# A change to a kernel

A Trainium2 kernel in raw Bass. Each change is traced through the code before it is run; then its result is given, and at the end why.

## The inputs

From the reference program:

~~~python
D_MODEL = 1024
BATCH = 1
SEQ = 512
DEPTH = 2
DEC_BATCH = 8
DEC_SEQ = 1
PAST_LEN = 4096
PAGE_SIZE = 128
F32 = jnp.float32
EPS = 1e-6
N_EVEN = (DEPTH + 1) // 2
N_ODD = DEPTH // 2
H_RET = 4
DK_RET = D_MODEL // 8
DV_RET = 2 * DK_RET
RET_CHUNK = 128
H_DIFF = 4
DH_DIFF = D_MODEL // 16
DV_DIFF = 2 * DH_DIFF
Q_BLOCK = 128
ROPE_THETA = 10000.0
RET_QK = H_RET * DK_RET
RET_V = H_RET * DV_RET
DIFF_QK = H_DIFF * 2 * DH_DIFF
DIFF_V = H_DIFF * DV_DIFF
EVEN_IN = 2 * RET_QK + 2 * RET_V + 2 * DIFF_QK + DIFF_V
EVEN_MIX = RET_V + DIFF_V
EVEN_SPLITS = (RET_QK, 2 * RET_QK, 2 * RET_QK + RET_V, 2 * RET_QK + 2 * RET_V,
               2 * RET_QK + 2 * RET_V + DIFF_QK, 2 * RET_QK + 2 * RET_V + 2 * DIFF_QK)
GMLP_E = 3 * D_MODEL
GMLP_GROUPS = 8
GMLP_CHUNK = 128
D_FF = 4 * D_MODEL
kernel_name = "hybrid_retention_diffattn_gmlp_decode_step"
~~~

The reference program's inputs, by name, type and shape:

~~~text
x_prompt: float32 [1, 512, 1024]
x_sample: float32 [8, 1, 1024]
state_ret: float32 [1, 8, 4, 128, 256]
cache_k: float32 [1, 320, 128, 4, 128]
cache_v: float32 [1, 320, 128, 4, 128]
page_table: int32 [8, 32]
rms_mix_g: float32 [2, 1024]
rms_ffn_g: float32 [2, 1024]
w_ffn_up: float32 [2, 1024, 4096]
w_ffn_down: float32 [2, 4096, 1024]
w_in_even: float32 [1, 1024, 4608]
w_out_even: float32 [1, 1536, 1024]
q_norm_g: float32 [1, 64]
k_norm_g: float32 [1, 64]
lam_q1: float32 [1, 64]
lam_k1: float32 [1, 64]
lam_q2: float32 [1, 64]
lam_k2: float32 [1, 64]
subln_g: float32 [1, 128]
w_in_odd: float32 [1, 1024, 6144]
ln_v_g: float32 [1, 3072]
ln_v_b: float32 [1, 3072]
w_s: float32 [1, 8, 128, 128]
b_s: float32 [1, 8, 128]
w_out_odd: float32 [1, 3072, 1024]
~~~

## The kernel

This version passes the check below. Parts that the changes do not touch are left out, as marked.

~~~python
import math
from contextlib import ExitStack
import concourse.bass as bass
import numpy as np
from concourse import mybir
DT = mybir.dt
F32, F32R, I32 = DT.float32, DT.float32r, DT.int32
ACT = mybir.ActivationFunctionType
ALU = mybir.AluOpType
AXX = mybir.AxisListType.X
P = 128
D = 1024
SEQ = 512
NS = 8
T = SEQ + NS
HALF = T // 2
KD = D // P
NT = SEQ // P
D_FF, E_G = 4096, 3072
PAST, PAGE = 4096, 128
NPAGES = PAST // PAGE
EPS = 1e-6
H = 4
DKR, DVR = 128, 256
DH = 64
# ... lines 26 to 28 left out
KC, CW = 4, 256
AHEAD = 3
N_IN, N_V = 18, 12
IN_COLS = ([3072 + CW * i for i in range(6)] + [CW * i for i in range(4)]
           + [c + CW * h for h in range(H) for c in (1024, 2048)])
PHASES = {}
def _phases():
    at = 0
# ... lines 37 to 40 left out
        PHASES[name] = (at, groups, macros)
# ... lines 42 to 46 left out
MID = ["up00", "up01", "u0", "u1", "up10", "up11"]
MID0 = {n: 2 * sum(PHASES[m][2] for m in MID[:i]) for i, n in enumerate(MID)}
GP = 2
# ... lines 50 to 56 stand in the diff
def kv_step(j):
    out = []
    if j < NG:
# ... lines 60 to 67 stand in the diff
        out.append(("soft3", j // GPS - 1))
    v = j - LAG
    if v >= 0:
# ... lines 71 to 76 stand in the diff
    for m in ROPED:
# ... lines 78 to 85 stand in the diff
        if 2 <= i < len(UNITS) + 2:
            after[at].append(("dB", i - 2))
        if 1 <= i < len(UNITS) + 1:
# ... lines 89 to 93 left out
    for h in range(H):
        line = [(11 + 2 * h, t) for t in range(NT + 1)] + [(12 + 2 * h, 0)]
        for i, at in enumerate(line):
            if i >= 2:
                after[at].append(("rC", h, i - 2))
            if 1 <= i < NT + 1:
                after[at].append(("rB", h, i - 1))
# ... lines 101 to 111 stand in the diff
    return after
AFTER = plan()
ORDER = [s for m in range(N_IN + 1) for t in range(NT + 1) for s in AFTER[m, t]]
TURN_FILL = {s: i for i, s in enumerate([s for s in ORDER if s[0] in ("turn", "dB")])}
OUT_FILL = {s: i for i, s in enumerate([s for s in ORDER if s[0] in ("qb", "snew", "dB", "rB", "pvT")])}
def constants():
    f = np.float32
    i = np.arange(P)
    ident = np.eye(P, dtype=f)
    causal = np.greater_equal(i[None, :], i[:, None]).astype(f)
# ... lines 122 to 128 stand in the diff
    g = np.array(GAMMA, np.float64)
    xi = np.ones((P, NT + 1, H))
# ... lines 131 to 141 stand in the diff
def wait(eng, sem, value):
    if isinstance(value, int) and value <= 0:
        return
    eng.wait_ge(sem, value)
# ... lines 146 to 163 left out
class Chain:
    def __init__(self, eng, sem):
        self.eng, self.sem, self.n = eng, sem, 0
    def __call__(self, ins):
        self.n += 1
        ins.then_inc(self.sem, 1)
        self.eng.wait_ge(self.sem, self.n)
class Chunk:
    def __init__(self, first, per, i, off):
        self.n = first + off + per * i
        self.slot = (first + off) % 4
        self.landed = 16 * ((first + off) // 2 + 1) + 8 * per * i
# ... lines 176 to 182 stand in the diff
            def __init__(self, start, end=None):
                self.at, self.end = (start + 31) & ~31, end or LIMIT
            def __call__(self, name, shape, dt=F32):
                tile = nc.alloc_sbuf_tensor_at(name, shape, dt, offset=self.at)
                self.at = (self.at + 4 * int(np.prod(shape[1:])) + 31) & ~31
                assert self.at <= self.end + 31, (name, self.at - self.end)
                return tile
        r = Region(nc.sbuf_base)
# ... lines 191 to 197 stand in the diff
        xg_hi = r("xg_hi", [P, KD, T], F32R)
        xg_lo = r("xg_lo", [P, KD, T], F32R)
        ones = r("ones", [P, P])
# ... lines 201 to 208 left out
        rstdB = r("rstdB", [P, T])
        sq = r("sq", [P, 2, T])
        sqsum = r("sqsum", [P, T])
# ... lines 212 to 224 stand in the diff
        rkn = r("rkn", [P, NT, 512])
        pq = r("pq", [P, 2, 512])
        aT = r("aT", [P, 512])
        over1 = r.at
        qT = r("qT", [P, H, SEQ])
        kT = r("kT", [P, H, SEQ])
        dvn = r("dvn", [P, NT, 512])
        over2 = r.at
# ... lines 233 to 244 stand in the diff
        vst = r("vst", [81, P])
        r = Region(over1, over2)
        ro = r("ro", [P, NT, 1024])
# ... lines 248 to 263 left out
        OTs, pn, zp, vTs, snw = (tiny[:, 64 * i:64 * i + 64] for i in range(5))
        rr = tiny[:, 320:340]
        mxm, nmx, zz, rz, rsd, mv = (tiny[:, 340 + 2 * i:342 + 2 * i] for i in range(6))
        dn4, so4, so4r = tiny[:, 352:356], tiny[0:NS, 356:360], tiny[0:NS, 360:364]
# ... lines 268 to 274 stand in the diff
        tmp2 = r("tmp2", [P, 2, T])
        bst5 = r("bst5", [P, 5, N_V, 6])
        sTs = r("sTs", [P, 24, NS])
# ... lines 278 to 291 left out
        wsr = r("wsr", [P, 8, P])
# ... lines 293 to 298 left out
        ps = ctx.enter_context(nc.psum_tensor("ps", [P, 8, 512], F32))
        NAT, PV, PAIR, TURN, OUT = (0, 1), (2, 3), (4, 5), 6, 7
# ... lines 301 to 304 left out
        def sem(name):
            return ctx.enter_context(nc.semaphore(name))
        const_loaded, x_loaded, vec_loaded, row_loaded, pt_loaded = (
            sem(n) for n in ("const_loaded", "x_loaded", "vec_loaded", "row_loaded", "pt_loaded"))
        raw_loaded = [sem(f"raw_loaded{i}") for i in range(2)]
        hi_made, lo_made, chunk_multiplied = sem("hi_made"), sem("lo_made"), sem("chunk_multiplied")
        xg_hi_made, xg_lo_made = sem("xg_hi_made"), sem("xg_lo_made")
        nat_ready, nat_read, acc_read = sem("nat_ready"), sem("nat_read"), sem("acc_read")
        sq_made, sq_summed = sem("sq_made"), sem("sq_summed")
        stat_ready, root_made, rstd_made = sem("stat_ready"), sem("root_made"), sem("rstd_made")
        mid_made, mid_hi_made, mid_lo_made, gelu_made = (
            sem(n) for n in ("mid_made", "mid_hi_made", "mid_lo_made", "gelu_made"))
        pro_turned, pro_copied, pro_root, pro_set = (sem(n) for n in ("pro_turned", "pro_copied", "pro_root", "pro_set"))
        lam_sums, lam_exps, lam_made = sem("lam_sums"), sem("lam_exps"), sem("lam_made")
        act_chain, dve_chain = sem("act_chain"), sem("dve_chain")
        turn_ready, turn_read, out_ready, out_read, pair_ready = (
            sem(n) for n in ("turn_ready", "turn_read", "out_ready", "out_read", "pair_ready"))
# ... lines 322 to 327 stand in the diff
        row_max, all_max, shifted, exped, o_copied, snew_rows = (
            sem(n) for n in ("row_max", "all_max", "shifted", "exped", "o_copied", "snew_rows"))
        d_max, d_exp, d_mixed, d_sq, d_ss, d_root, d_done = (
            sem(n) for n in ("d_max", "d_exp", "d_mixed", "d_sq", "d_ss", "d_root", "d_done"))
        r_masked, r_state, r_stats, r_root, r_done, ret_stored = (
            sem(n) for n in ("r_masked", "r_state", "r_stats", "r_root", "r_done", "ret_stored"))
        s_zeroed, s_turned, s_placed, k_masked, outer_ready, state_made, s_out = (
            sem(n) for n in ("s_zeroed", "s_turned", "s_placed", "k_masked", "outer_ready", "state_made", "s_out"))
        s0_loaded = [sem(f"s0_loaded{i}") for i in range(2)]
        s0_stored = [sem(f"s0_stored{i}") for i in range(2)]
        so_stats, so_root, so_done = sem("so_stats"), sem("so_root"), sem("so_done")
        f_z, f_squared, f_ss, f_root, f_done = (sem(n) for n in ("f_z", "f_squared", "f_ss", "f_root", "f_done"))
        mix_ready, mix_hi, mix_lo = sem("mix_ready"), sem("mix_hi"), sem("mix_lo")
# ... lines 341 to 343 left out
        ein_ready, ein_read, lnrow_used, gate_loaded, lnb_loaded = (
            sem(n) for n in ("ein_ready", "ein_read", "lnrow_used", "gate_loaded", "lnb_loaded"))
        y_turned, y_copied, stored = sem("y_turned"), sem("y_copied"), sem("stored")
        SCALE = float(DH) ** -0.5
# ... lines 348 to 357 left out
        def lo(dve, c):
            if isinstance(c.n, int) and c.n >= CHUNKS:
                return
            dve.wait_ge(hi_made, c.n + 1)
            dve.tensor_tensor(w_lo[:, c.slot], raw[:, c.slot % 2], w_hi[:, c.slot].bitcast(F32),
                              ALU.subtract).then_inc(lo_made, 1)
        def multiplied(name, mac):
            c0, groups, _ = PHASES[name]
# ... lines 366 to 368 left out
        def _(sp):
            sp.dma_start(cst[:, :], consts).then_inc(const_loaded, 16)
            for row, v in ((0, rms_mix_g), (16, rms_ffn_g), (32, ln_v_g), (56, ln_v_b), (80, subln_g)):
                n = int(np.prod(v.shape)) // P
                sp.dma_start(vst[row:row + n, :], v.rearrange("l (k p) -> (l k) p", p=P)).then_inc(vec_loaded, 16)
            sp.dma_start(xss[:, :], xs_dram).then_inc(x_loaded, 16)
            sp.dma_start(xst[:, :, :], x_prompt[0].rearrange("(t p) d -> p t d", p=P)).then_inc(x_loaded, 16)
            def chunk_in(c, w, g, at):
# ... lines 377 to 385 stand in the diff
                    for mm in range(per):
                        for g in range(groups):
                            chunk_in(Chunk(c0, groups * per, i, groups * mm + g), w, g, CW * per * i + CW * mm)
                repeat(sp, macros // per, step, first=1)
            def mlp(layer):
# ... lines 391 to 397 stand in the diff
                stream(f"u{h}", w_in_odd[0][:, 1536 * h:1536 * h + 1536], 2)
                stream(f"oo{h}", w_out_odd[0][1536 * h:1536 * h + 1536, :], 4)
            mlp(1)
# ... lines 401 to 408 stand in the diff
                sp.wait_ge(s0_stored[i], 16 * NS // 2)
        @block.gpsimd
        def _(pool):
            pool.memset(ones[:, :], 1.0).then_inc(pro_set, 1)
            pool.dma_start(ptb[:, :], page_table.rearrange("s n -> (s n)").unsqueeze(0)).then_inc(pt_loaded, 16)
            pool.dma_start(sug[:, :], subln_g[0].partition_broadcast(P)).then_inc(row_loaded, 16)
            for i, v in enumerate((q_norm_g, k_norm_g)):
# ... lines 416 to 439 stand in the diff
                if n == 0:
                    wait(pool, stat_ready, e - 1)
                    pool.tensor_copy(sqsum[:, :], sq[:, k % 2, :]).then_inc(sq_summed, 1)
                else:
                    pool.wait_ge(sq_summed, k)
                    pool.tensor_tensor(sqsum[:, :], sqsum[:, :], sq[:, k % 2, :], ALU.add).then_inc(sq_summed, 1)
# ... lines 446 to 465 left out
            def gate(half):
                name = f"u{half}"
                def make(b, n):
                    pool.wait_ge(gelu_made, n + (MID0[name] - MID0["u0"] + 1))
                    wait(pool, mid_lo_made, n + (MID0[name] - 1))
# ... lines 471 to 478 left out
            pool.wait_ge(ret_stored, 16 * H)
            for n in range(KD):
                add_square(1, n)
# ... lines 482 to 488 stand in the diff
                           ).then_inc(gate_loaded, 16)
            pool.dma_start(lnrow[:, :], ln_v_g[0].partition_broadcast(NS)).then_inc(gate_loaded, 16)
            pool.wait_ge(lnrow_used, 1)
# ... lines 492 to 498 left out
        def _(act):
# ... lines 500 to 519 left out
            act.activation(rootN, ssN, ACT.Sqrt, scale=1.0 / D, bias=EPS).then_inc(pro_root, 1)
            act.wait_ge(lam_sums, 1)
            act.activation(lamv[:, 2:4], lamv[:, 0:2], ACT.Exp).then_inc(lam_exps, 1)
            def evacuate(m, t):
# ... lines 524 to 529 left out
                func = ACT.Copy
                if m in ROPED:
                    i = ROPED.index(m)
# ... lines 533 to 539 stand in the diff
                    dst = dvn[:, t, cols] if t < NT else svs[:, cols]
                else:
                    h, gate = (m - 10) // 2, (m - 10) % 2
                    cols = slice(DVR * h, DVR * h + DVR)
                    if gate:
                        func = ACT.Silu
                        if t < NT:
                            wait(act, r_done, NT * (h - 1) + t + 1)
                        dst = sg[:, t, :] if t < NT else srg[:, cols]
                    else:
# ... lines 550 to 559 left out
                        dst = rv[:, 1 - h % 2, t, :] if t < NT else srv[:, cols]
                act.activation(dst, src, func, scale=rstdN[rows, t:t + 1]).then_inc(nat_read, 1)
            def act_step(step):
                kind, i = step[0], step[1] if len(step) > 1 else None
                if kind == "rope" and i < 4:
                    n = ROPED.index(i)
                    act.wait_ge(nat_read, 5 * (i + 1))
                    wait(act, roped, n)
                    act.activation(swp[:, :, :], stg[:, n % 3], ACT.Square).then_inc(rope_squared, 1)
                    act.wait_ge(rope_summed, n + 1)
                    act.activation(rr, rr, ACT.Sqrt, scale=1.0 / DH, bias=EPS).then_inc(rope_rooted, 1)
                elif kind == "turn":
                    hh = step[2]
                    act.wait_ge(turn_ready, TURN_FILL[step] + 1)
                    dst = {0: qT, 2: kT, 6: rqT, 8: rkT}[i & ~1][:, 2 * (i % 2) + hh, :]
                    act.activation(dst, ps[:, TURN, :], ACT.Copy).then_inc(turn_read, 1)
                    if i in (2, 3) and hh == 1:
# ... lines 577 to 583 stand in the diff
                elif kind == "qb":
                    wait(act, k_scored, GPS * (i - 1))
                    act.wait_ge(out_ready, OUT_FILL[step] + 1)
                    act.activation(Qb[:, i % 2, :], ps[:, OUT, :], ACT.Copy).then_inc(out_read, 1)
                elif kind == "snew":
                    act.wait_ge(out_ready, OUT_FILL[step] + 1)
# ... lines 590 to 601 stand in the diff
                    q = UNITS[i][0]
                    nk = P * (q + 1)
                    act.wait_ge(d_max, i + 1)
                    if i:
                        act.wait_ge(turn_ready, TURN_FILL["dB", i - 1] + 1)
                    for m in range(2):
                        e = act.activation(pq[:, m, 0:nk], ps[:, PAIR[m], 0:nk], ACT.Exp, bias=nmx[:, m:m + 1],
                                           scale=SCALE, accum_out=zz[:, m:m + 1])
# ... lines 610 to 724 left out
            c0, _, macros = PHASES["v"]
            def v_step(i):
                for mm in range(2):
# ... lines 728 to 732 left out
                    for t in range(NT + 1):
                        if t < NT:
                            act.wait_ge(nat_ready, NT * mac + (NT * N_IN + t + 1))
# ... lines 736 to 738 left out
                        dst = vn[:, t, span(CW * mac, CW)] if t < NT else vs[:, span(CW * mac, CW)]
                        act.activation(dst, ps[rows, t, 0:CW], ACT.Gelu, scale=rstdN[rows, t:t + 1]).then_inc(nat_read, 1)
# ... lines 741 to 744 left out
            act.wait_ge(R_ready, 1)
            act.activation(RB[:, 0:4, :], ps[:, 7, :].rearrange("p (g t) -> p g t", g=4), ACT.Copy)
# ... lines 747 to 753 stand in the diff
            mlp(1, 3, None)
            for k in range(KD):
# ... lines 756 to 758 left out
            for i in range(2):
                act.wait_ge(y_turned, KD + 1 + i)
                act.activation(yss[:, 512 * i:512 * i + 512], ps[0:NS, 4 + i, :], ACT.Copy).then_inc(y_copied, 1)
        @block.vector
        def _(dve):
# ... lines 764 to 785 left out
            def rope_step(m):
# ... lines 787 to 817 left out
                chain(dve.tensor_tensor(xa[:, :, 1, :], xa[:, :, 1, :], sa[:, :, 1, :], ALU.add))
                if not diff:
                    dec = (C["xi"] if m < 8 else C["kd"]).rearrange("p (t h) -> p t h", h=H)[:, :, 2 * (m % 2):2 * (m % 2) + 2]
# ... lines 821 to 826 stand in the diff
                dve.tensor_copy(row[:, cols], x[0:NS, NT, :]).then_inc(roped, 1)
            def dve_step(step):
                kind, i = step[0], step[1] if len(step) > 1 else None
                if kind == "rope":
# ... lines 831 to 865 stand in the diff
                    for m in range(2):
                        last = dve.tensor_reduce(mxm[:, m:m + 1], ps[:, PAIR[m], 0:nk], AXX, ALU.max)
                    chain(last)
                    wait(dve, d_exp, i)
                    dve.tensor_scalar(nmx, mxm, -SCALE, None, ALU.mult).then_inc(d_max, 1)
# ... lines 871 to 896 left out
                    dve.tensor_tensor(scm[:, :], ps[:, PAIR[0], 0:P], C["causal"], ALU.mult).then_inc(r_masked, 1)
# ... lines 898 to 907 left out
                elif kind == "rB":
                    c = NT * step[1] + step[2]
                    dve.wait_ge(out_ready, OUT_FILL[step] + 1)
                    dve.tensor_copy(onat[:, :], ps[:, OUT, 0:DVR]).then_inc(out_read, 1)
                    dve.wait_ge(out_read, OUT_FILL[step] + 1)
                    chain(dve.bn_stats(bst, onat[:, :]))
                    wait(dve, r_root, c)
                    dve.bn_aggr(mv, bst).then_inc(r_stats, 1)
                elif kind == "rC":
# ... lines 917 to 920 left out
                    out = ro[:, n, DVR * h:DVR * h + DVR]
                    chain(dve.tensor_scalar(out, onat[:, :], mv[:, 0:1], rsd[:, 1:2], ALU.subtract, ALU.mult))
# ... lines 923 to 935 stand in the diff
            def mask_keys(s):
                wait(dve, outer_ready, s - 1)
                dve.tensor_scalar(kmask[:, s % 2, :], srk, ident[0:NS, s:s + 1], None, ALU.mult).then_inc(k_masked, 1)
# ... lines 939 to 1019 left out
            def expand(name, gelu, e=None):
                c0, groups, macros = PHASES[name]
                def step(i):
                    for mm in range(2):
# ... lines 1024 to 1029 left out
                        for b in range(2):
                            n = 4 * i + 2 * mm + b
                            wait(dve, mid_made, n + (MID0[name] - 1))
# ... lines 1033 to 1038 left out
                repeat(dve, macros // 2, step, first=1)
            def mlp(layer, e, following):
                expand(f"up{layer}0", False, e)
# ... lines 1042 to 1047 stand in the diff
            def v_step(i):
                for mm in range(2):
                    splits(c0, 4, i, 2 * mm)
# ... lines 1051 to 1054 left out
                    for t in range(NT + 1):
                        dve.wait_ge(nat_read, 5 * mac + (5 * N_IN + t + 1))
# ... lines 1057 to 1072 left out
            dve.wait_ge(v_root, 1)
            chain(dve.reciprocal(lnr, lnr))
            for t in range(NT):
# ... lines 1076 to 1082 stand in the diff
            dve.wait_ge(R_copied, 1)
            def gate_block(c):
                g = c // 3
# ... lines 1086 to 1089 left out
                dve.scalar_tensor_tensor(blk, ps[:, 1 + c % 4, :].rearrange("p (t c) -> p t c", t=NT),
                                         vecs[:, LG + c:LG + c + 1], tb[:, c % 2, :].unsqueeze(1).broadcast_to([P, NT, P]),
                                         ALU.mult, ALU.add).then_inc(ein_read, 1)
# ... lines 1093 to 1106 left out
        def _(pe):
# ... lines 1108 to 1122 left out
            def natural(m_chunks, t, bank):
                tok = slice(P * t, P * t + (P if t < NT else NS))
                out = ps[0:P if t < NT else NS, bank, 0:CW]
                for g in range(2):
                    for k in range(KC):
                        kk, slot = KC * g + k, m_chunks[g].slot
# ... lines 1129 to 1136 left out
            def pe_step(step):
                kind, i = step[0], step[1] if len(step) > 1 else None
# ... lines 1139 to 1146 left out
                elif kind == "qb":
                    pe.wait_ge(roped, 2)
                    wait(pe, out_read, OUT_FILL[step])
                    pe.matmul(ps[:, OUT, :], ident[0:NS, i:i + 1].broadcast_to([NS, P]), sqs, start=True, stop=True
                              ).then_inc(out_ready, 1)
                elif kind == "snew":
                    pe.wait_ge(snew_rows, 1)
                    wait(pe, out_read, OUT_FILL[step])
                    pe.matmul(ps[:, OUT, 0:64], ones[0:NS, :], sexp, start=True, stop=True).then_inc(out_ready, 1)
# ... lines 1156 to 1174 stand in the diff
                    q, h = UNITS[i]
                    nk = P * (q + 1)
                    if i == 0:
                        pe.wait_ge(turn_read, TURN_FILL["turn", 3, 1] + 1)
                    wait(pe, d_exp, i)
                    for m in range(2):
                        rows, out = slice(DH * m, DH * m + DH), ps[:, PAIR[m], 0:nk]
                        pe.matmul(out, qT[rows, h, P * q:P * q + P], kT[rows, h, 0:nk], start=True, stop=False,
                                  skip_group_check=True)
                        last = pe.matmul(ps[:, PAIR[m], nk - P:nk], ident, C["hide"], start=False, stop=True,
                                         skip_group_check=True)
# ... lines 1186 to 1273 left out
            def wide(name, per, src_hi, src_lo, ready, counts, e=None, first=1):
                c0, groups, macros = PHASES[name]
                def step(i):
                    for mm in range(per):
                        s = mm % 2
                        wait(pe, acc_read, 2 * per * i + (BLOCK0[name] + 2 * mm - 2))
                        for g in range(groups):
# ... lines 1281 to 1283 left out
                            for blk in range(2):
                                for k in range(KC):
                                    for hf in range(2):
                                        tok = slice(HALF * hf, HALF * hf + HALF)
                                        out = ps[:, 4 * s + 2 * blk + hf, 0:HALF]
                                        kk, cols = KC * g + k, slice(P * blk, P * blk + P)
# ... lines 1290 to 1293 left out
                                        mm_ = pe.matmul(out, wl, xh, start=False, stop=kk == KC * groups - 1,
                                                        skip_group_check=True)
# ... lines 1296 to 1301 left out
            def squares(e):
                pe.wait_ge(sq_summed, KD * e)
                pe.wait_ge(acc_read, BLOCK0[{1: "up00", 2: "u0", 3: "up10"}[e]])
                if e == 2:
                    for t in range(NT + 1):
                        rows = P if t < NT else NS
                        pe.matmul(ps[0:rows, 5, t:t + 1], sqsum[:, P * t:P * t + rows], ones[:, 0:1], start=True, stop=True,
                                  skip_group_check=True)
# ... lines 1310 to 1320 left out
            c0, _, macros = PHASES["v"]
            def v_step(i):
                for mm in range(2):
                    mac = 2 * i + mm
                    cs = [Chunk(c0, 4, i, 2 * mm + g) for g in range(2)]
                    pe.wait_ge(lo_made, cs[1].n + 1)
                    for t in range(NT + 1):
                        if isinstance(mac, int) and mac == 0:
                            pe.wait_ge(xg_lo_made, KD * 3)
                            pe.wait_ge(acc_read, BLOCK0["u0"])
                        else:
                            pe.wait_ge(nat_read, 5 * mac + (5 * N_IN - 5 + t + 1))
                        natural(cs, t, t)
                        if isinstance(mac, int) and mac == 0 and t == 1:
# ... lines 1335 to 1341 stand in the diff
            pe.wait_ge(ws_masked, 1)
            pe.wait_ge(nat_read, 5 * (N_IN + N_V))
            for g in range(8):
# ... lines 1345 to 1348 left out
            for c in range(24):
                wait(pe, ein_read, c - 3)
# ... lines 1351 to 1355 left out
            for c in range(24):
                last = pe.matmul(ps[:, 5, NS * c:NS * c + NS], vs[:, P * c:P * c + P], dg[:, c // 3, :], start=True, stop=True,
                                 skip_group_check=True)
# ... lines 1359 to 1377 left out
_INS = ["x_prompt", "x_sample", "state_ret", "cache_k", "cache_v", "page_table", "rms_mix_g", "rms_ffn_g", "w_ffn_up",
        "w_ffn_down", "w_in_even", "w_out_even", "q_norm_g", "k_norm_g", "lam_q1", "lam_k1", "lam_q2", "lam_k2", "subln_g",
        "w_in_odd", "ln_v_g", "ln_v_b", "w_s", "b_s", "w_out_odd"]
# ... lines 1381 to 1387 stand in the diff
        arrays[f"in_{name}"] = a
# ... lines 1389 to 1394 stand in the diff
~~~

## The check

Each version is built for the chip and then run in the instruction-level simulator with its race detector on. The run must end, and the outputs must be finite and agree with the reference within bounds. A version can fail by a data race, a semaphore race, a deadlock, NaN or inf, wrong values, a read of memory that it has not written, or a refusal by the build. The simulator fills memory that was never written with NaN and refuses most reads of bytes that still belong to an earlier tile.

## Change 1, to the kernel above

~~~diff
--- before.py
+++ after.py
@@ -50,7 +50,7 @@
 GPS = NPAGES // GP
 NG = NS * GPS
 LAG = GPS + 2
-KSLOTS, VSLOTS = 2, 2
+KSLOTS, VSLOTS = 3, 3
 STEPS = NG + LAG
 ROPED = (0, 1, 2, 3, 6, 7, 8, 9)
 UNITS = [(q, h) for q in range(NT) for h in range(H)]
@@ -60,8 +60,8 @@
         out.append(("K", j))
         if (j + 1) % GPS == 0:
             out.append(("soft1", j // GPS))
-            if j // GPS + 2 < NS:
-                out.append(("qb", j // GPS + 2))
+        if j >= GPS and j % GPS == 4 and j // GPS + 1 < NS:
+            out.append(("qb", j // GPS + 1))
     if j >= GPS and j % GPS == 0 and j // GPS <= NS:
         out.append(("soft2", j // GPS - 1))
     if j >= GPS and j % GPS == 1 and j // GPS <= NS:
@@ -71,6 +71,8 @@
         out.append(("V", v))
         if (v + 1) % GPS == 0:
             out.append(("pvT", v // GPS))
+    if 0 <= v + 1 < NG:
+        out.append(("split", v + 1))
     return out
 def plan():
     after = {(m, t): [] for m in range(N_IN + 1) for t in range(NT + 1)}
@@ -78,8 +80,8 @@
         after[m + 1, 0].append(("rope", m))
         after[m + 2, 0].append(("turn", m, 0))
         after[m + 2, 1].append(("turn", m, 1))
-    after[3, 1].append(("qb", 0))
-    after[3, 2].append(("qb", 1))
+    after[2, 3].append(("qb", 0))
+    after[2, 4].append(("qb", 1))
     after[4, 1].append(("snew",))
     slots = [(m, t) for m in range(6, 11) for t in range(NT + 1)]
     for i, at in enumerate(slots):
@@ -101,11 +103,12 @@
             if i < NT:
                 after[at].append(("rA", h, i))
     step = 0
-    for m in range(4, N_IN):
+    for m in range(3, N_IN):
         for t in range(NT + 1):
             for _ in range(2):
-                after[m, t] += kv_step(step)
-                step += 1
+                if step < STEPS:
+                    after[m, t] += kv_step(step)
+                    step += 1
     while step < STEPS:
         after[N_IN, NT] += kv_step(step)
         step += 1
@@ -122,7 +125,7 @@
     hide = np.where(i[None, :] > i[:, None], f(-1e30), f(0)).astype(f)
     pos = np.concatenate([np.arange(SEQ), np.full(P, PAST)]).astype(f)
     def tables(d):
-        inv = (f(1.0) / np.power(f(10000.0), np.arange(0, d, 2, dtype=f) / f(d)).astype(f)).astype(f)
+        inv = (f(1.0) / np.power(10000.0, np.arange(0, d, 2) / d).astype(f)).astype(f)
         ang = (pos[:, None] * inv[None, :]).astype(f)
         return tuple(fn(ang).astype(f).reshape(NT + 1, P, d // 2).transpose(1, 0, 2).reshape(P, -1)
                      for fn in (np.cos, np.sin))
@@ -131,11 +134,12 @@
     kd = np.full((P, NT + 1, H), DKR ** -0.5)
     xi[:, :NT] = (g[None, :] ** (i[:, None] + 1.0))[:, None]
     kd[:, :NT] *= (g[None, :] ** -(i[:, None] + 1.0))[:, None]
-    parts = [ident, causal, hide, *tables(DKR), *tables(DH), xi.reshape(P, -1).astype(f), kd.reshape(P, -1).astype(f)]
+    fold = np.equal(i[:, None] % NS, np.arange(NS)[None, :]).astype(f)
+    parts = [ident, causal, hide, fold, *tables(DKR), *tables(DH), xi.reshape(P, -1).astype(f), kd.reshape(P, -1).astype(f)]
     return np.concatenate(parts, axis=1).astype(f)
 CONST_AT = {}
 NCONST = 0
-for _n, _w in (("ident", P), ("causal", P), ("hide", P), ("cosr", 5 * 64), ("sinr", 5 * 64), ("cosd", 5 * 32),
+for _n, _w in (("ident", P), ("causal", P), ("hide", P), ("fold", NS), ("cosr", 5 * 64), ("sinr", 5 * 64), ("cosd", 5 * 32),
                ("sind", 5 * 32), ("xi", 20), ("kd", 20)):
     CONST_AT[_n] = (NCONST, _w)
     NCONST += _w
@@ -176,7 +180,7 @@
 def build(nc, x_prompt, x_sample, state_ret, cache_k, cache_v, page_table, rms_mix_g, rms_ffn_g, w_ffn_up, w_ffn_down,
           w_in_even, w_out_even, q_norm_g, k_norm_g, lam_q1, lam_k1, lam_q2, lam_k2, subln_g, w_in_odd, ln_v_g,
           ln_v_b, w_s, b_s, w_out_odd, consts,
-          y_prompt, y_sample, ret_prompt, ret_sample, k_prompt, v_prompt, k_sample, v_sample, gv_sample):
+          y_prompt, y_sample, ret_prompt, ret_sample, k_prompt, v_prompt, k_sample, v_sample, gv_sample, x_kept):
     with ExitStack() as ctx:
         LIMIT = nc.sbuf_usable_end
         class Region:
@@ -191,7 +195,9 @@
         cst = r("cst", [P, NCONST])
         C = {n: cst[:, a:a + w] for n, (a, w) in CONST_AT.items()}
         ident = C["ident"]
+        x_at = r.at
         xT = r("xT", [P, KD, T])
+        x_end = r.at
         raw = r("raw", [P, 2, KC, CW])
         w_hi = r("w_hi", [P, 4, KC, CW], F32R)
         w_lo = r("w_lo", [P, 4, KC, CW], F32R)
@@ -212,13 +218,15 @@
         base = r.at
         r = Region(shared, base)
         swp = r("swp", [P, 5, CW])
-        osb = r("osb", [NS, 512])
+        osb = r("osb", [2 * NS, 512])
         gqk = r("gqk", [P, 2, DH])
         sug = r("sug", [P, P])
         r = Region(base)
-        kbuf = r("kbuf", [P, KSLOTS, GP, 512])
-        vbuf = r("vbuf", [P, VSLOTS, GP, 512])
-        Sc = r("Sc", [P, 3, NPAGES + 1, 8])
+        vat = r.at + (KSLOTS - 1) * GP * 2048
+        kbuf = [r(f"kbuf{i}", [P, GP, 512]) for i in range(KSLOTS - 1)]
+        vbuf = [r(f"vbuf{i}", [P, GP, 512]) for i in range(VSLOTS - 1)]
+        Sc = r("Sc", [P, 2, NPAGES + 1, 8])
+        Ps = r("Ps", [P, 2, NPAGES, 2 * NS], F32R)
         Qb = r("Qb", [P, 2, 512])
         rqT = r("rqT", [P, H, SEQ])
         rkT = r("rkT", [P, H, SEQ])
@@ -233,12 +241,21 @@
         stg = r("stg", [P, 3, 5, CW])
         r.at = over2 + 4 * 4096
         end2 = r.at
-        smp = r("smp", [NS, 5, 512])
-        sqs, sks, svs, srq, srk = (smp[:, i, :] for i in range(5))
-        tiny = r("tiny", [P, 560])
+        smp = r("smp", [NS, 4, 512])
+        sqs, sks, svs, srq = (smp[:, i, :] for i in range(4))
+        srk = sks
+        tiny = r("tiny", [P, 490])
         doN = r("doN", [P, NT, 512])
         srg = r("srg", [NS, 1024])
         ptb = r("ptb", [1, NS * NPAGES], I32)
+        r = Region(x_at, x_end)
+        kbuf.append(r(f"kbuf{KSLOTS - 1}", [P, GP, 512]))
+        vbuf.append(r(f"vbuf{VSLOTS - 1}", [P, GP, 512]))
+        v_hi = r("v_hi", [P, 2, GP, 512], F32R)
+        r = Region(vat)
+        v_lo = [r(f"v_lo{i}", [P, GP, 512], F32R) for i in range(VSLOTS - 1)]
+        r = Region(x_at + GP * 2048, x_end)
+        v_lo.append(r(f"v_lo{VSLOTS - 1}", [P, GP, 512], F32R))
         r = Region(over1, over2)
         xst = r("xst", [P, NT, D])
         xss = r("xss", [NS, D])
@@ -268,7 +285,7 @@
         bst, bso, mvo = tiny[:, 364:370], tiny[0:NS, 370:394], tiny[0:NS, 394:402]
         mx8, mxa = tiny[:, 402:410], tiny[:, 410:418]
         snat, sexp = tiny[0:NS, 418:426], tiny[0:NS, 426:490]
-        zi = tiny[:, 490:554]
+        zi = tiny[:, 426:490]
         fo, fq, fr = snw[:, 0:32], snw[:, 32:64], zp[:, 0:32]
         r = Region(base)
         tmp1 = r("tmp1", [P, 2, T])
@@ -322,6 +339,8 @@
         k_loaded = [sem(f"k_loaded{i}") for i in range(KSLOTS)]
         v_loaded = [sem(f"v_loaded{i}") for i in range(VSLOTS)]
         k_scored, v_used = sem("k_scored"), sem("v_used")
+        v_hi_made, v_lo_made, p_hi_made, p_lo_made = (sem(n) for n in ("v_hi_made", "v_lo_made", "p_hi_made", "p_lo_made"))
+        x_saved, x_back = sem("x_saved"), sem("x_back")
         rope_squared, rope_summed, rope_rooted, roped = (
             sem(n) for n in ("rope_squared", "rope_summed", "rope_rooted", "roped"))
         k_stored, v_stored = sem("k_stored"), sem("v_stored")
@@ -377,9 +396,50 @@
                 wait(sp, lo_made, c.n - 1)
                 rows = w.rearrange("(g k p) n -> g p k n", k=KC, p=P)[g]
                 sp.dma_start(raw[:, c.slot % 2], rows[:, :, span(at, CW)]).then_inc(raw_loaded[c.slot % 2], 16)
-            for m, col in enumerate(IN_COLS):
-                for g in range(2):
-                    chunk_in(Chunk(0, 0, 0, 2 * m + g), w_in_even[0], g, col)
+            def page(dst, cache, s, n, done):
+                at = s * NPAGES + n
+                pg = sp.value_load(ptb[0:1, at:at + 1], min_val=0, max_val=cache.shape[1] - 1)
+                sp.dma_start(dst, cache[0][bass.ds(pg, 1)].rearrange("a t h d -> (a t) (h d)")).then_inc(done, 16)
+            def keys_in(j):
+                wait(sp, k_scored, j - KSLOTS + 1)
+                for i in range(GP):
+                    page(kbuf[j % KSLOTS][:, i, :], cache_k, j // GPS, GP * (j % GPS) + i, k_loaded[j % KSLOTS])
+            def values_in(v):
+                wait(sp, v_used, v - VSLOTS + 1)
+                for i in range(GP):
+                    page(vbuf[v % VSLOTS][:, i, :], cache_v, v // GPS, GP * (v % GPS) + i, v_loaded[v % VSLOTS])
+            def in_chunk(c):
+                if c < 2 * N_IN:
+                    chunk_in(Chunk(0, 0, 0, c), w_in_even[0], c % 2, IN_COLS[c // 2])
+                elif c < PHASES["up00"][0]:
+                    m, g = divmod(c - 2 * N_IN, 3)
+                    chunk_in(Chunk(0, 0, 0, c), w_out_even[0], g, CW * m)
+            for c in range(AHEAD + 2):
+                in_chunk(c)
+            sp.wait_ge(pro_copied, 10)
+            sp.dma_start(x_kept, xT[:, :, :]).then_inc(x_saved, 16)
+            sp.wait_ge(pt_loaded, 16)
+            for j in range(KSLOTS - 1):
+                keys_in(j)
+            sp.wait_ge(xg_lo_made, KD)
+            sp.wait_ge(x_saved, 16)
+            keys_in(KSLOTS - 1)
+            for v in range(VSLOTS):
+                values_in(v)
+            for m in range(N_IN + 1):
+                if m < N_IN:
+                    in_chunk(2 * m + AHEAD + 2)
+                for t in range(NT + 1):
+                    for step in AFTER[m, t]:
+                        if step[0] == "K" and step[1] + KSLOTS < NG:
+                            keys_in(step[1] + KSLOTS)
+                        if step[0] == "V" and step[1] + VSLOTS < NG:
+                            values_in(step[1] + VSLOTS)
+                if m < N_IN:
+                    in_chunk(2 * m + AHEAD + 3)
+            sp.wait_ge(v_used, NG)
+            sp.wait_ge(k_scored, NG)
+            sp.dma_start(xT[:, :, :], x_kept).then_inc(x_back, 16)
             def stream(name, w, per):
                 c0, groups, macros = PHASES[name]
                 def step(i):
@@ -391,7 +451,8 @@
                 for h in range(2):
                     stream(f"up{layer}{h}", w_ffn_up[layer][:, 2048 * h:2048 * h + 2048], 2)
                     stream(f"dn{layer}{h}", w_ffn_down[layer][2048 * h:2048 * h + 2048, :], 2)
-            stream("oe", w_out_even[0], 4)
+            for c in range(2 * N_IN + AHEAD + 2, PHASES["up00"][0]):
+                in_chunk(c)
             mlp(0)
             stream("v", w_in_odd[0][:, E_G:2 * E_G], 2)
             for h in range(2):
@@ -401,8 +462,8 @@
             sp.wait_ge(y_copied, 10)
             sp.dma_start(y_prompt[0].rearrange("(t p) d -> p t d", p=P), yst[:, :, :]).then_inc(stored, 16)
             sp.dma_start(y_sample.rearrange("s l d -> s (l d)"), yss[:, :]).then_inc(stored, 16)
-            sp.wait_ge(stored, 16 * 5)
-            sp.wait_ge(k_stored, 32)
+            sp.wait_ge(stored, 16 * 4)
+            sp.wait_ge(k_stored, 48)
             sp.wait_ge(v_stored, 16)
             sp.wait_ge(ret_stored, 16 * H)
             for i in range(2):
@@ -416,24 +477,21 @@
                 pool.dma_start(gqk[:, i, :], v[0].partition_broadcast(P)).then_inc(row_loaded, 16)
             for i, v in enumerate((lam_q1, lam_q2, lam_k1, lam_k2)):
                 pool.dma_start(pq[:, 0, DH * i:DH * i + DH], v[0].partition_broadcast(P)).then_inc(row_loaded, 16)
-            pool.wait_ge(pt_loaded, 16)
-            def page(dst, cache, s, n, done):
-                at = s * NPAGES + n
-                pg = pool.value_load(ptb[0:1, at:at + 1], min_val=0, max_val=cache.shape[1] - 1)
-                pool.dma_start(dst, cache[0][bass.ds(pg, 1)].rearrange("a t h d -> (a t) (h d)")).then_inc(done, 16)
-            for j in range(STEPS):
-                if j < NG:
-                    wait(pool, k_scored, j - KSLOTS + 1)
-                    for i in range(GP):
-                        page(kbuf[:, j % KSLOTS, i, :], cache_k, j // GPS, GP * (j % GPS) + i, k_loaded[j % KSLOTS])
-                if j >= GPS and j % GPS == 0 and j // GPS <= NS:
-                    pool.wait_ge(row_max, j // GPS)
-                    pool.partition_all_reduce(mxa, mx8, P, bass.bass_isa.ReduceOp.max).then_inc(all_max, 1)
-                v = j - LAG + 1
-                if 0 <= v < NG:
-                    wait(pool, v_used, v - VSLOTS + 1)
-                    for i in range(GP):
-                        page(vbuf[:, v % VSLOTS, i, :], cache_v, v // GPS, GP * (v % GPS) + i, v_loaded[v % VSLOTS])
+            pool.wait_ge(lo_made, AHEAD)
+            for m in range(N_IN + 1):
+                if m < N_IN:
+                    lo(pool, Chunk(0, 0, 0, 2 * m + AHEAD))
+                for t in range(NT + 1):
+                    for kind, i, *_ in [s + (0,) for s in AFTER[m, t]]:
+                        if kind == "soft1":
+                            pool.wait_ge(row_max, i + 1)
+                            pool.partition_all_reduce(mxa, mx8, P, bass.bass_isa.ReduceOp.max).then_inc(all_max, 1)
+                        elif kind == "split":
+                            pool.wait_ge(v_hi_made, i + 1)
+                            pool.tensor_tensor(v_lo[i % VSLOTS][:, :, :], vbuf[i % VSLOTS][:, :, :],
+                                               v_hi[:, i % 2].bitcast(F32), ALU.subtract).then_inc(v_lo_made, 1)
+                if m < N_IN:
+                    lo(pool, Chunk(0, 0, 0, 2 * m + 1 + AHEAD))
             def add_square(e, n):
                 k = KD * (e - 1) + n
                 pool.wait_ge(sq_made, k + 1)
@@ -482,7 +540,8 @@
             mlp(0)
             for n in range(KD):
                 add_square(2, n)
-            pool.dma_start(wsr[:, :, :], w_s[0].rearrange("g t s -> t g s")).then_inc(gate_loaded, 16)
+            for g in (0, 4):
+                pool.dma_start(wsr[:, g:g + 4, :], w_s[0, g:g + 4].rearrange("g t s -> t g s")).then_inc(gate_loaded, 16)
             pool.dma_start(bsB[:, :, :].rearrange("p g t -> p (g t)"),
                            b_s[0].rearrange("g t -> (g t)").partition_broadcast(P)).then_inc(gate_loaded, 16)
             pool.dma_start(w00[:, :], w_s[0][:, 0, 0].partition_broadcast(NS), allow_slow_non_contiguous=True
@@ -533,7 +592,7 @@
                     if t == 0 and i >= 3:
                         act.wait_ge(turn_ready, TURN_FILL["turn", ROPED[i - 3], 1] + 1)
                         if ROPED[i - 3] in (2, 3):
-                            act.wait_ge(k_stored, 32)
+                            act.wait_ge(k_stored, 48)
                     dst = stg[rows, i % 3, t, :]
                 elif m in (4, 5):
                     cols = slice(CW * (m - 4), CW * (m - 4) + CW)
@@ -577,7 +636,7 @@
                         act.dma_start(k_prompt[0, 0].rearrange("(t p) h d -> p t (h d)", p=P)[:, :, CW * (i - 2):CW * (i - 1)],
                                       stg[:, i % 3, 0:NT, :]).then_inc(k_stored, 16)
                     if i == 3 and hh == 1:
-                        act.dma_start(k_sample[0].rearrange("s l h d -> s (l h d)"), sks).then_inc(stored, 16)
+                        act.dma_start(k_sample[0].rearrange("s l h d -> s (l h d)"), sks).then_inc(k_stored, 16)
                     if i == 6 and hh == 0:
                         act.dma_start(v_prompt[0, 0].rearrange("(t p) h d -> p t (h d)", p=P), dvn[:, :, :]).then_inc(v_stored, 16)
                         act.dma_start(v_sample[0].rearrange("s l h d -> s (l h d)"), svs).then_inc(stored, 16)
@@ -590,12 +649,20 @@
                     act.activation(snw, ps[:, OUT, 0:64], ACT.Copy).then_inc(out_read, 1)
                 elif kind == "soft2":
                     act.wait_ge(shifted, i + 1)
-                    act.activation(Sc[:, i % 3], Sc[:, i % 3], ACT.Exp, scale=SCALE).then_inc(exped, 1)
+                    act.activation(Sc[:, i % 2], Sc[:, i % 2], ACT.Exp, scale=SCALE).then_inc(exped, 1)
+                elif kind == "soft3":
+                    act.wait_ge(exped, i + 1)
+                    wait(act, v_used, GPS * (i - 1))
+                    act.activation(Ps[:, i % 2, :, 0:NS], Sc[:, i % 2, 0:NPAGES, :], ACT.Copy).then_inc(p_hi_made, 1)
+                elif kind == "split":
+                    act.wait_ge(v_loaded[i % VSLOTS], 16 * GP * (i // VSLOTS + 1))
+                    wait(act, v_used, i - 1)
+                    act.activation(v_hi[:, i % 2], vbuf[i % VSLOTS][:, :, :], ACT.Copy).then_inc(v_hi_made, 1)
                 elif kind == "pvT":
                     act.wait_ge(v_used, GPS * (i + 1))
                     if i:
                         act.wait_ge(out_ready, OUT_FILL["pvT", i - 1] + 1)
-                    act.activation(osb[:, :], ps[0:NS, PV[i % 2], :], ACT.Copy).then_inc(o_copied, 1)
+                    act.activation(osb[:, :], ps[0:2 * NS, PV[i % 2], :], ACT.Copy).then_inc(o_copied, 1)
                     act.wait_ge(out_ready, OUT_FILL[step] + 1)
                     act.activation(OTs[:, 8 * i:8 * i + 8], ps[:, OUT, 0:8], ACT.Copy).then_inc(out_read, 1)
                 elif kind == "dE":
@@ -747,7 +814,7 @@
             act.activation(RB[:, 4:8, :], ps[:, 0, :].rearrange("p (g t) -> p g t", g=4), ACT.Copy).then_inc(R_copied, 1)
             act.wait_ge(vs_done, 1)
             act.dma_start(gv_sample[0].rearrange("s l e -> s (l e)"), vs[:, :]).then_inc(stored, 16)
-            act.wait_ge(stored, 48)
+            act.wait_ge(stored, 32)
             for h in range(2):
                 expand(f"u{h}", True, g_hi)
                 project(f"oo{h}", 4, 3 if h else None)
@@ -821,6 +888,8 @@
                     x4 = x.rearrange("p t (h c) -> p t h c", h=2)
                     chain(dve.tensor_tensor(x4, x4, dec.unsqueeze(3).broadcast_to([P, 5, 2, DKR]), ALU.mult))
                 cols = slice(CW * (m % 2), CW * (m % 2) + CW)
+                if m == 8:
+                    dve.wait_ge(k_stored, 48)
                 if m >= 8:
                     dve.tensor_copy(rkn[:, :, cols], x[:, 0:NT, :])
                 row = {0: sqs, 2: sks, 6: srq, 8: srk}[m & ~1]
@@ -831,35 +900,38 @@
                     rope_step(i)
                 elif kind == "snew":
                     dve.wait_ge(roped, 4)
-                    chain(dve.tensor_tensor(osb[:, :], sqs, sks, ALU.mult))
-                    chain(dve.tensor_reduce(snat, osb[:, :].rearrange("p (a b) -> p a b", b=DH), AXX, ALU.add))
+                    chain(dve.tensor_tensor(osb[0:NS, :], sqs, sks, ALU.mult))
+                    chain(dve.tensor_reduce(snat, osb[0:NS, :].rearrange("p (a b) -> p a b", b=DH), AXX, ALU.add))
                     dve.tensor_tensor(sexp.rearrange("p (s c) -> p s c", s=NS), snat.unsqueeze(1).broadcast_to([NS, NS, 8]),
                                       ident[0:NS, 0:NS].unsqueeze(2).broadcast_to([NS, NS, 8]), ALU.mult).then_inc(snew_rows, 1)
                 elif kind == "K":
                     s, g, slot = i // GPS, i % GPS, i % KSLOTS
                     if g == 0:
                         dve.wait_ge(out_read, OUT_FILL["qb", s] + 1)
-                        wait(dve, v_used, GPS * (s - 2))
+                        wait(dve, p_lo_made, s - 1)
                     dve.wait_ge(k_loaded[slot], 16 * GP * (i // KSLOTS + 1))
-                    kk = kbuf[:, slot]
+                    kk = kbuf[slot][:, :, :]
                     chain(dve.tensor_tensor(kk, kk, Qb[:, s % 2, :].unsqueeze(1).broadcast_to([P, GP, 512]), ALU.mult))
-                    dve.tensor_reduce(Sc[:, s % 3, GP * g:GP * g + GP, :].rearrange("p a b -> p (a b)"),
+                    dve.tensor_reduce(Sc[:, s % 2, GP * g:GP * g + GP, :].rearrange("p a b -> p (a b)"),
                                       kk.rearrange("p a (b c) -> p (a b) c", c=DH), AXX, ALU.add).then_inc(k_scored, 1)
                 elif kind == "soft1":
                     dve.wait_ge(k_scored, GPS * (i + 1))
                     dve.wait_ge(out_read, OUT_FILL["snew",] + 1)
-                    chain(dve.tensor_copy(Sc[:, i % 3, NPAGES, :], snw[:, 8 * i:8 * i + 8]))
+                    chain(dve.tensor_copy(Sc[:, i % 2, NPAGES, :], snw[:, 8 * i:8 * i + 8]))
                     wait(dve, all_max, i)
-                    dve.tensor_reduce(mx8, Sc[:, i % 3].rearrange("p n c -> p c n"), AXX, ALU.max).then_inc(row_max, 1)
+                    dve.tensor_reduce(mx8, Sc[:, i % 2].rearrange("p n c -> p c n"), AXX, ALU.max).then_inc(row_max, 1)
                 elif kind == "soft2":
                     dve.wait_ge(all_max, i + 1)
-                    dve.tensor_tensor(Sc[:, i % 3], Sc[:, i % 3], mxa.unsqueeze(1).broadcast_to([P, NPAGES + 1, 8]),
+                    dve.tensor_tensor(Sc[:, i % 2], Sc[:, i % 2], mxa.unsqueeze(1).broadcast_to([P, NPAGES + 1, 8]),
                                       ALU.subtract).then_inc(shifted, 1)
                 elif kind == "soft3":
                     dve.wait_ge(exped, i + 1)
-                    dve.tensor_copy(pn[:, 8 * i:8 * i + 8], Sc[:, i % 3, NPAGES, :])
-                    chain(dve.tensor_reduce(zp[:, 8 * i:8 * i + 8], Sc[:, i % 3, 0:NPAGES, :].rearrange("p n c -> p c n"),
-                                            AXX, ALU.add))
+                    dve.tensor_copy(pn[:, 8 * i:8 * i + 8], Sc[:, i % 2, NPAGES, :])
+                    dve.tensor_reduce(zp[:, 8 * i:8 * i + 8], Sc[:, i % 2, 0:NPAGES, :].rearrange("p n c -> p c n"),
+                                      AXX, ALU.add)
+                    dve.wait_ge(p_hi_made, i + 1)
+                    dve.tensor_tensor(Ps[:, i % 2, :, NS:2 * NS], Sc[:, i % 2, 0:NPAGES, :],
+                                      Ps[:, i % 2, :, 0:NS].bitcast(F32), ALU.subtract).then_inc(p_lo_made, 1)
                 elif kind == "dA":
                     nk = P * (UNITS[i][0] + 1)
                     dve.wait_ge(pair_ready, i + 1)
@@ -923,13 +995,9 @@
                     dve.wait_ge(nat_read, 5 * (11 + 2 * h) + n + 1)
                     dve.tensor_tensor(out, out, sg[:, n, :], ALU.mult).then_inc(r_done, 1)
             for m in range(N_IN + 1):
-                if m < N_IN:
-                    lo(dve, Chunk(0, 0, 0, 2 * m + AHEAD))
                 for t in range(NT + 1):
                     for step in AFTER[m, t]:
                         dve_step(step)
-                if m < N_IN:
-                    lo(dve, Chunk(0, 0, 0, 2 * m + 1 + AHEAD))
             dve.wait_ge(v_used, NG)
             dve.wait_ge(r_done, NT * H)
             dve.memset(qTm[:, :, :], 0.0).then_inc(s_zeroed, 1)
@@ -1042,6 +1110,8 @@
                 project(f"dn{layer}0", 2)
                 expand(f"up{layer}1", False)
                 project(f"dn{layer}1", 2, following)
+            dve.wait_ge(lo_made, 2 * N_IN + AHEAD)
+            dve.wait_ge(x_back, 16)
             project("oe", 4, 1)
             mlp(0, 1, 2)
             c0, _, macros = PHASES["v"]
@@ -1076,7 +1146,7 @@
                 dve.tensor_scalar(vn[:, t, :], vn[:, t, :], mvN[:, 2 * t:2 * t + 1], lnr[:, t:t + 1], ALU.subtract, ALU.mult
                                   ).then_inc(v_normed, 1)
             chain(dve.tensor_scalar(vs[:, :], vs[:, :], mvN[0:NS, 8:9], lnr[0:NS, 4:5], ALU.subtract, ALU.mult))
-            dve.wait_ge(gate_loaded, 16 * 4)
+            dve.wait_ge(gate_loaded, 16 * 5)
             dve.tensor_tensor(vs[:, :], vs[:, :], lnrow[:, :], ALU.mult).then_inc(lnrow_used, 1)
             chain(dve.tensor_tensor(dg[:, :, :], ident[0:NS, 0:NS].unsqueeze(1).broadcast_to([NS, 8, NS]),
                                     w00[:, :].unsqueeze(2).broadcast_to([NS, 8, NS]), ALU.mult))
@@ -1156,19 +1226,21 @@
                 elif kind == "V":
                     s, g, slot = i // GPS, i % GPS, i % VSLOTS
                     if g == 0:
-                        pe.wait_ge(exped, s + 1)
+                        pe.wait_ge(p_lo_made, s + 1)
                         wait(pe, o_copied, s - 1)
-                    pe.wait_ge(v_loaded[slot], 16 * GP * (i // VSLOTS + 1))
+                    pe.wait_ge(v_lo_made, i + 1)
                     for p in range(GP):
                         n = GP * g + p
-                        last = pe.matmul(ps[0:NS, PV[s % 2], :], Sc[:, s % 3, n, :], vbuf[:, slot, p, :],
-                                         start=n == 0, stop=n == NPAGES - 1)
+                        out, pp = ps[0:2 * NS, PV[s % 2], :], Ps[:, s % 2, n, :]
+                        pe.matmul(out, pp, v_hi[:, i % 2, p, :], start=n == 0, stop=False, skip_group_check=True)
+                        last = pe.matmul(out, pp, v_lo[slot][:, p, :], start=False, stop=n == NPAGES - 1,
+                                         skip_group_check=True)
                     last.then_inc(v_used, 1)
                 elif kind == "pvT":
                     pe.wait_ge(o_copied, i + 1)
                     wait(pe, out_read, OUT_FILL[step])
                     for h in range(H):
-                        last = pe.matmul(ps[:, OUT, 2 * h:2 * h + 2], osb[:, P * h:P * h + P], ident[0:NS, 2 * h:2 * h + 2],
+                        last = pe.matmul(ps[:, OUT, 2 * h:2 * h + 2], osb[:, P * h:P * h + P], C["fold"][0:2 * NS, 2 * h:2 * h + 2],
                                          start=True, stop=True)
                     last.then_inc(out_ready, 1)
                 elif kind == "dA":
@@ -1335,7 +1407,7 @@
                             squares(2)
             repeat(pe, macros // 2, v_step, first=1)
             pe.wait_ge(root_made, 2)
-            pe.wait_ge(gate_loaded, 16 * 4)
+            pe.wait_ge(gate_loaded, 16 * 5)
             for g in range(8):
                 last = turn(ps[:, 5 + g // 4, P * (g % 4):P * (g % 4) + P], wsr[:, g, :], P)
             last.then_inc(ws_turned, 1)
@@ -1381,7 +1453,7 @@
 def kernel(**inputs):
     import concourse.bacc as bacc
     from concourse.bass_utils import run_bass_kernel_spmd
-    nc = bacc.Bacc("TRN2", target_bir_lowering=False, num_devices=1, dynamic_dma_scratch_size=2048)
+    nc = bacc.Bacc("TRN2", target_bir_lowering=False, num_devices=1, dynamic_dma_scratch_size=1024)
     arrays, args = {}, []
     for name in _INS + ["consts"]:
         a = np.ascontiguousarray(inputs[name]) if name in inputs else constants()
@@ -1389,6 +1461,7 @@
         args.append(nc.dram_tensor(f"in_{name}", a.shape, mybir.dt.from_np(a.dtype), kind="ExternalInput").ap())
     for i, shape in enumerate(_OUTS):
         args.append(nc.dram_tensor(f"out_{i}", shape, F32, kind="ExternalOutput").ap())
+    args.append(nc.dram_tensor("x_kept", (P, KD, T), F32, kind="Internal").ap())
     build(nc, *args)
     r = run_bass_kernel_spmd(nc, [arrays], core_ids=[0])
     return tuple(r.results[0][f"out_{i}"] for i in range(len(_OUTS)))
~~~

### Trace

1. Hunks, in order.
 - KSLOTS and VSLOTS go from 2 to 3; qb moves to j%16==4; a "split" step is added; qb 0/1 move to (2,3) and (2,4); kv steps start at m=3.
 - Rope frequencies are formed in float64; a `fold` constant of 8 columns is added.
 - `x_kept` is added. kbuf2, vbuf2, v_hi and v_lo2 overlay xT; v_lo0/1 overlay vbuf0/1.
 - Sc goes to 2 slots; Ps is new; osb has 16 rows; srk aliases sks; zi aliases sexp.
 - Page loads move from Pool to SP; lo for the IN phase moves from DVE to Pool.
 - wsr loads as two DMAs; counts change (k_stored 48, stored 32 and 64, gate_loaded 80); the DMA scratch is halved.

2. Schedule. Steps 0 to 145 go two per (m,t) from (3,0); 15·5·2 = 150 places suffice, and `if step < STEPS` stops the rest. soft1(0) is j=15, pair 7, at (4,2); snew is at (4,1), so its output comes earlier. Rope 3 is at (4,0), so `roped, 4` is reachable. qb 0 at (2,3) needs `roped, 2`; rope 1 is at (2,0). qb 2 comes at j=20 and needs `k_scored` 16, met at j=15; it is used at j=32. qb 7 comes at j=100. No fill is missing.

3. Value order. split i is at j=i+17 and V i at j=i+18. soft3(s) is at 16s+17, just before V 16s at 16s+18. The Activation soft3 waits `GPS*(i-1)`: for i=2 this is v_used 16, reached at j=33, while soft3(2) is at j=49. Last trip: split 127 at j=144, V 127 at j=145. Each wait points to an earlier step.

4. Overlay bytes. xT holds 8·520·4 = 16640. kbuf2 takes 0–4096, vbuf2 4096–8192, v_hi 8192–16384. v_lo2 at x_at+4096 coincides with vbuf2. vat is 2·4096 past base, exactly vbuf0, so v_lo is an in-place subtraction under an F32R name. Pool writes v_lo before `pe.wait_ge(v_lo_made, i + 1)` opens the read.

5. Can the overlay destroy xT early? SP waits `xg_lo_made, KD` and `x_saved, 16` before `keys_in(KSLOTS - 1)` and every values_in. v_hi is written after v_loaded, hence after those waits. The save follows `pro_copied, 10`; the copies themselves are in omitted lines, so whether 10 covers all of xT is not visible. The restore waits `v_used, NG` and `k_scored, NG`, covering the PE and DVE readers, and v_used covers Pool and Activation transitively. DVE waits `x_back, 16` before project "oe".

6. Slot reuse. `values_in(v)` waits v_used ≥ v−2, so V v−3 has finished with the slot. v_hi alternates: split i waits v_used ≥ i−1, so V i−2 is done, and that V needed Pool's subtraction. keys_in(j) waits k_scored ≥ j−2. Each slot semaphore gets 32 per fill, and the next fill is issued only after consumption; a wait for 32·(fill+1) cannot be met by mixed halves.

7. Sc and Ps. K of sample s with g=0 waits p_lo_made ≥ s−1, so soft3 of s−2, including Activation's read through `p_hi_made`, is over. Ps low halves are written after p_hi_made, itself after v_used for s−2. zp lost its chain call, but the later subtraction increments p_lo_made on the same in-order DVE, and the final DVE part waits `v_used, NG`, downstream of it. Sc's second slot is therefore sufficient.

8. lo on Pool. Pool waits lo_made 3, then makes chunks 2m+3 and 2m+4; m=17 gives 37 and 38, total 39 = 2·18+3, which DVE awaits before resuming. The two writers of lo_made are thereby ordered. SP's in_chunk(2m+5) waits 2m+4, given by Pool at the start of m; in_chunk(2m+6) waits 2m+5, given at its end. PE at m needs only chunks 2m and 2m+1. m=17 loads 39 and 40; the tail starts at 41, and oe runs 36–47 in groups of 3, matching `divmod`.

9. Can SP block in a circle? K j's page is requested at K j−3, V v's at V v−3, so every load precedes its use in ORDER. Pool's split waits only on Activation's split of the same place, whose waits lie earlier; its soft1 waits on DVE's soft1, whose K pages are already issued. The x_back DMA precedes chunk 41, which DVE needs only later. No cycle appears in the printed lines.

10. Aliases. srk is written at rope 8 after `k_stored, 48`: two prompt DMAs and k_sample, issued at (4,1) and (5,1). DVE's own snew read of sks at (4,1) is earlier, and the wait stands before the copy. zi covers sexp's 64 columns; sexp is read by the snew matmul, confirmed through out_read at soft1. The zi writer is left out, but belongs by name with the final softmax sums. Stored: v_sample and gv give 32, two y stores give 64. gate_loaded: 2+1+1+1 = 5.

11. Matmul. Ps slices are [128,16] and v_hi and v_lo slices [128,512], all F32R; one bank, the first with start at n=0, the rest accumulating. The Trainium skill allows an output of at most 512 fp32 per bank, met exactly. Rows 0–7 hold the hi part, 8–15 the lo part; fold[i,c] is 1 where i%8==c, so K=16 sums both. Constant order in `parts` and CONST_AT agrees. GpSimd touches only SBUF here; the page DMAs now on SP are plain copies, which the skill assigns to HWDGE.

12. Space per partition: Ps +4096, cst +32, Sc −1056, smp −2048, tiny 2240 to 1984, −256: net +768. The scratch falls by 1024 if it counts per partition, so the total need does not grow. wsr halves its rows per DMA, 1024 to 512, matching the halved scratch.

13. Numbers. hi/lo splitting on both operands keeps near-fp32 products. The float64 rope power changes angles by about 4096·1e-7 rad at most, small.

14. No fault is established. The riskiest access is the reuse of xT, closed by `sp.wait_ge(x_saved, 16)`, `xg_lo_made, KD` and `dve.wait_ge(x_back, 16)`; the unseen pro_copied total is what remains. The forecast is a pass.

Verdict before the run: it passes the check (chance of passing: 77 in 100).

### Result

The version passed the check.

## Why change 1 passed

A near version deadlocked:

~~~text
DeadlockException: Deadlock detected!
simulate(): machine quiescent with 34 timeline(s) still parked — deadlock:
  core 0 I-12134: parked on SemWait { wait: SyncWait { sync_type: semaphore, id: 140, ant_name: Some("k_loaded2"), wait_mode: sem_ge_imm, wait_value: Some(320), wait_reg: None }, receive_overhead_ns: 7 }
  core 0 I-1330: parked on SemWait { wait: SyncWait { sync_type: semaphore, id: 108, ant_name: Some("lo_made"), wait_mode: sem_ge_imm, wait_value: Some(15), wait_reg: None }, receive_overhead_ns: 0 }
[cut]
~~~

From that version to this one:

~~~diff
--- before.py
+++ after.py
@@ -412,4 +412,7 @@
                 if c < 2 * N_IN:
                     chunk_in(Chunk(0, 0, 0, c), w_in_even[0], c % 2, IN_COLS[c // 2])
+                elif c < PHASES["up00"][0]:
+                    m, g = divmod(c - 2 * N_IN, 3)
+                    chunk_in(Chunk(0, 0, 0, c), w_out_even[0], g, CW * m)
             for c in range(AHEAD + 2):
                 in_chunk(c)
@@ -425,7 +428,7 @@
                 values_in(v)
             for m in range(N_IN + 1):
+                if m < N_IN:
+                    in_chunk(2 * m + AHEAD + 2)
                 for t in range(NT + 1):
-                    if m < N_IN and t in (1, 3):
-                        in_chunk(2 * m + AHEAD + 2 + t // 2)
                     for step in AFTER[m, t]:
                         if step[0] == "K" and step[1] + KSLOTS < NG:
@@ -433,4 +436,6 @@
                         if step[0] == "V" and step[1] + VSLOTS < NG:
                             values_in(step[1] + VSLOTS)
+                if m < N_IN:
+                    in_chunk(2 * m + AHEAD + 3)
             sp.wait_ge(v_used, NG)
             sp.wait_ge(k_scored, NG)
@@ -447,5 +452,6 @@
                     stream(f"up{layer}{h}", w_ffn_up[layer][:, 2048 * h:2048 * h + 2048], 2)
                     stream(f"dn{layer}{h}", w_ffn_down[layer][2048 * h:2048 * h + 2048, :], 2)
-            stream("oe", w_out_even[0], 4)
+            for c in range(2 * N_IN + AHEAD + 2, PHASES["up00"][0]):
+                in_chunk(c)
             mlp(0)
             stream("v", w_in_odd[0][:, E_G:2 * E_G], 2)
~~~

The riskiest place is SP's queue: it loads both weight chunks and pages, and `chunk_in` blocks on `wait(sp, lo_made, c.n - 1)`. Pool supplies that count for even chunks only at the end of `m`, after that `m`'s splits. The second `in_chunk(2 * m + AHEAD + 3)` now follows the `t` loop, so SP has issued every page of this `m` before it blocks. The first one needs only `lo_made` 2m+4, which Pool gives before its steps.

In the near version that second load stood before the steps of `t` 3. At `m` 5 it is chunk 16 and waits for `lo_made` 15, the value printed. Pool gives 15 with chunk 14, after (5,4). There split 11 (j=28) needs V page 11, which SP issues at V 8 (j=26, place (5,3)), behind the blocked load. K 29 needs slot 2's tenth fill, 320, also printed, issued at K 26 in (5,3). The engines behind the two ids are likely SP and DVE; the split wait lies in the cut text.

The oe change removes a second circle, not run: Pool's chunk 36 at the end of `m` 16 would await a load behind `sp.wait_ge(v_used, NG)`, while splits of `m` 17 remain. The waits come from the code.

On a chip. No chip run of this version is shown, and a pass in the simulator leaves that open.

The trace in hindsight. The forecast was right. Step 8 decided it: it matched `in_chunk(2m+5)` to 2m+4 at the start of `m`, `in_chunk(2m+6)` to 2m+5 at its end, and loads 39 and 40 to the tail at 41. Step 9 found no cycle in the printed lines from the three-step page lead and Pool's waits, but did not say that the second weight load must stand behind the pages of its `m`; that placement is what the near run tests. The `pro_copied` total in step 5, the `zi` writer in step 10 and the PE chunk needs in step 8 rested on left-out lines; the pass settles them for the simulator only.

To carry over. When one queue carries both weight loads and page loads, place each blocking weight load against the consumer's steps: every page that the consumer needs before it raises the awaited count must already be issued ahead of that wait.
